# A change to a kernel

A Trainium2 kernel in Tile. Each change is traced through the code before it is run; then its result is given, and at the end why.

## The inputs

From the reference program:

~~~python
D_MODEL = 1024
BATCH = 1
SEQ = 1024
DEPTH = 1
DEC_BATCH = 1
DEC_SEQ = 1024
PAST_LEN = 128
GRID_W = 64
GLA_HEADS = 4
GLA_DK = 64
GLA_DV = 128
GLA_KEY = GLA_HEADS * GLA_DK
GLA_VAL = GLA_HEADS * GLA_DV
GLA_RANK = 16
GLA_TAU = 16.0
GLA_CHUNK = 64
POOL_GROUPS = 4
POOL_GC = 64
POOL_WIDTH = POOL_GROUPS * POOL_GC
POOL_WINDOWS = (2, 4, 8, 16)
NA_HEADS = 4
NA_HD = 64
NA_WIDTH = NA_HEADS * NA_HD
NA_WIN_R = 8
NA_WIN_C = 16
N_BRANCH = 3
D_FF = -(-8 * D_MODEL // (3 * 256)) * 256
DEEPNORM_ALPHA = (2 * DEPTH) ** 0.25
DEEPNORM_BETA = (8 * DEPTH) ** -0.25
LN_EPS = 1e-5
RMS_EPS = 1e-6
IN_SIZES = (GLA_KEY, GLA_KEY, GLA_VAL, GLA_VAL, 2 * GLA_RANK, POOL_WIDTH, 3 * NA_WIDTH, N_BRANCH * D_MODEL)
D_IN = sum(IN_SIZES)
IN_OFFSETS = [int(v) for v in np.cumsum(IN_SIZES)[:-1]]
kernel_name = 'hybrid_gla_pool_natten_encoder'
_first_inputs = setup_inputs
_narrow_inputs = setup_inputs
~~~

The reference program's inputs, by name, type and shape:

~~~text
x_prompt: float32 [1, 1024, 1024]
x_sample: float32 [1, 1024, 1024]
w_in: float32 [1, 1024, 5664]
gla_up_f: float32 [1, 16, 256]
gla_up_b: float32 [1, 16, 256]
gla_bias_f: float32 [1, 256]
gla_bias_b: float32 [1, 256]
gla_norm: float32 [1, 128]
pool_w: float32 [1, 4, 64, 64]
pool_scale: float32 [1, 256]
na_rpb: float32 [1, 4, 15, 31]
w_br_a: float32 [1, 512, 1024]
w_br_b: float32 [1, 256, 1024]
w_br_c: float32 [1, 256, 1024]
w_out: float32 [1, 1024, 1024]
ln1_g: float32 [1, 1024]
ln1_b: float32 [1, 1024]
w_gate: float32 [1, 1024, 2816]
w_up: float32 [1, 1024, 2816]
w_down: float32 [1, 2816, 1024]
ln2_g: float32 [1, 1024]
ln2_b: float32 [1, 1024]
~~~

## The kernel

This version passes the check below. Parts that the changes do not touch are left out, as marked.

~~~python
from collections import deque
import numpy as np
import concourse.bass as bass
import concourse.tile as tile
from concourse import mybir
F32 = mybir.dt.float32
F32R = mybir.dt.float32r
U32 = mybir.dt.uint32
AF = mybir.ActivationFunctionType
ALU = mybir.AluOpType
PSUM = bass.MemoryType.PSUM
DRAM = bass.MemoryType.DRAM
T = 1024
D = 1024
NK = 8
DFF = 2816
NF = DFF // 128
ALPHA = 2.0 ** 0.25
LN_EPS = 1e-5
# ... lines 20 to 29 stand in the diff
class Side:
    def __init__(self):
        self.q = deque()
        self.credit = 0.0
        self.rate = 0.0
    def attach(self, steps, over_us):
        self.q.extend(steps)
        self.rate = len(self.q) / max(over_us, 1e-6)
        self.credit = 0.0
    def tick(self, us):
        self.credit += us * self.rate
        while self.credit >= 1.0 and self.q:
            self.credit -= 1.0
            self.q.popleft()()
    def drain(self):
        while self.q:
            self.q.popleft()()
# ... lines 47 to 57 stand in the diff
    def bank(self, tag="m"):
# ... lines 59 to 106 stand in the diff
            j = 0
            c0 = c0 % 512
        else:
            i, j = k // u["per"], k % u["per"]
        return u["hi"][i][:, j, c0:c0 + n], u["lo"][i][:, j, c0:c0 + n]
    def chunk(self, us, fn, units=(), ahead=AHEAD):
        self.chunks.append(dict(us=us, fn=fn, units=list(units), ahead=ahead))
    def hook(self, fn):
        self.chunk(0.0, fn)
    def run(self):
        order = []
        t = 0.0
        seen = set()
        for c in self.chunks:
            c["t"] = t
# ... lines 122 to 131 stand in the diff
            c["fn"]()
# ... lines 133 to 145 stand in the diff
    def const_gla(self):
        nc, ins, ct, q = self.nc, self.ins, self.ct, self.nc.sync
        self.up = ct([128, 4, 128], "up", F32R)
        raw = self.page("upr")
        raw3 = raw.rearrange("p (h c) -> p h c", h=4)
        nc.vector.memset(raw, 0.0)
        self.zb = ct([128, 4], "zb")
        for i, n in enumerate("fb"):
            for r in range(3):
                q.dma_start(out=raw3[64 * i + 16 * r:64 * i + 16 * r + 16, :, 64 * i:64 * i + 64],
                            in_=ins["gla_up_" + n][0].rearrange("r (h d) -> r h d", h=4))
# ... lines 157 to 164 left out
        def fin():
            nc.scalar.copy(self.up, raw3)
            for p in (32, 96):
                sl = slice(p, p + 32)
                nc.vector.tensor_tensor(out=self.up[sl], in0=raw3[sl], in1=self.up[sl], op=ALU.subtract)
        return [fin]
    def const_gla2(self):
        nc, ins, ct, q = self.nc, self.ins, self.ct, self.nc.sync
# ... lines 173 to 183 left out
    def const_misc(self):
        nc, ins, ct, q = self.nc, self.ins, self.ct, self.nc.sync
# ... lines 186 to 203 left out
        nc, ins, ct, q = self.nc, self.ins, self.ct, self.nc.gpsimd
# ... lines 205 to 233 left out
            def f():
                b = self.bank("s")
                g = self.G[pr][hf][:, j0:j0 + 7, :]
                nc.tensor.matmul(b[:, 0:280], mt[:, 128:256], g.rearrange("p j c -> p (j c)"), start=True, stop=True)
                nc.vector.tensor_copy(g, b[:, 0:280].rearrange("p (j c) -> p j c", j=7))
                bc = lambda x: x.rearrange("p (o c) -> p o c", o=1).to_broadcast([128, 7, 40])
                nc.vector.copy_predicated(g, bc(outm[:, 40 * hf:40 * hf + 40]), bc(mt[:, 0:40]))
            return f
        return [mask] + [fin(pr, hf, j0) for pr in range(2) for hf in range(2) for j0 in (0, 7)]
    def xload(self, s, half, st, hs=(0, 1)):
# ... lines 244 to 264 left out
    def w_cols(self, name, c0, n, k0=0, nk=NK):
        return self.ins[name][0, k0 * 128:(k0 + nk) * 128, c0:c0 + n].rearrange("(k p) c -> p k c", p=128)
    def fm_product(self, b, u, xT, th, last=True):
        for k in range(NK):
            p = xT[k][th]
            self.mm3(b, self.w(u, k, 0, 128), (p.hi, p.lo), k == 0, k == NK - 1)
            if k == 3 or (last and k == 7):
                self.side.tick(12 * MM512)
    def fm_unit(self, S, c0, evac):
        u = self.unit(self.w_cols("w_in", c0, 128), [128, NK, 128])
        for th in range(2):
            def f(th=th):
                b = self.bank("m")
                self.fm_product(b, u, S.xT, th, False)
                evac(b, th)
                self.side.tick(12 * MM512)
            self.chunk(24 * MM512, f, [u])
    def tm_block(self, S, c0, evac):
        us = [self.unit(self.w_cols("w_in", c0, 256, 4 * i, 4), [128, 4, 256]) for i in range(2)]
        def part(tp):
# ... lines 285 to 295 left out
        for tp in range(4):
            self.chunk(24 * MM512, part(tp), us)
    def cv_lr(self, S):
        nc = self.nc
        S.lrT = [None, None]
        S.cv = self.dram.tile([T, 256], F32, tag="cv", name="cv")
        banks = {}
        ks = ((0, 3), (3, 3), (6, 2))
        for hf in range(2):
            if hf:
# ... lines 306 to 314 stand in the diff
                            if i == 0:
                                banks[t] = self.bank("m")
                            for kk in range(n):
                                k = k0 + kk
                                self.mm3(banks[t][:, 0:288], self.xt(S, k, t), self.w(u, kk, 0, 288), k == 0, k == NK - 1)
                            if i == 2:
                                self.cv_evac(S, banks.pop(t), t)
                        self.side.tick(2 * n * 3 * 0.123)
                    self.chunk(2 * n * 3 * 0.123, f, [u], 2.5)
    def cv_evac(self, S, b, t):
# ... lines 325 to 330 left out
        src = b[:, 256:288].rearrange("p (d r) -> p d r", d=2)
# ... lines 332 to 340 left out
        if t % 4 == 3:
            lrp = S.lrp
            def step():
                b2 = self.bank("s")
                for i in range(4):
                    sl = slice(i * 128, i * 128 + 128)
# ... lines 347 to 358 left out
        st = {}
# ... lines 360 to 441 left out
        def f(b, tp):
            p = self.page("v")
            self.nc.scalar.copy(p, b)
            S.v[pr].append(p)
# ... lines 446 to 448 left out
        def f(b, tp):
            t = self.page("ogt")
            nc.scalar.activation(t, b, AF.Tanh, scale=0.5)
            nc.vector.scalar_tensor_tensor(out=t, in0=t, scalar=1.0, in1=b, op0=ALU.add, op1=ALU.mult)
            t4 = t.rearrange("p (i c) -> p i c", c=128)
            g = self.gn.rearrange("p (o c) -> p o c", o=1).to_broadcast([128, 4, 128])
            nc.gpsimd.tensor_tensor(out=t4, in0=t4, in1=g, op=ALU.mult)
            S.og[pr].append(t)
# ... lines 457 to 460 left out
        st = {}
# ... lines 462 to 465 left out
            def f():
                b = self.bank("s")
                for j in range(4 * b_, 4 * b_ + 4):
                    nc.tensor.transpose(b[:, (j % 4) * 128:(j % 4) * 128 + 128], blk(S.k[h], j), self.ident)
                p = self.page("kt")
                nc.scalar.copy(p, b)
                st.setdefault("kt", []).append(p)
# ... lines 473 to 554 left out
        S.ya = [[None, None] for _ in range(4)]
        steps = []
# ... lines 557 to 586 left out
        steps = []
        S.yb = [[None, None] for _ in range(2)]
# ... lines 589 to 632 left out
        def f(b, th):
            p = self.page("cq")
            self.nc.scalar.activation(p, b, AF.Copy, scale=-0.125)
            S.cq[pr].append(p)
        return f
    def ck_evac(self, S, pr):
        def f(b, th):
            hi, lo = self.page("ckh", F32R), self.page("ckl", F32R)
            self.split_psum(b, hi, lo)
            S.ck[pr].append(Pair(hi, lo))
# ... lines 643 to 645 left out
        S.cvh = []
# ... lines 647 to 653 left out
        st = {}
        S.yc[pr] = [None, None]
# ... lines 656 to 754 left out
            def f():
                if g < 16:
                    score(g)
                    if g + 2 < 16:
                        prep(g + 2)
                if 0 <= g - 2 < 16:
                    transp(g - 2)
                if 0 <= g - 3 < 16:
                    pv(g - 3)
            return f
        return load, [lambda: (prep(0), prep(1))] + [step(g) for g in range(19)]
    def gate_branch(self, S, br, wname, nk, get_y, first, last):
        nc = self.nc
        per = 512 // (nk * 128)
        ub = None
        for f_ in range(NK):
            if f_ % per == 0:
                ub = self.unit(self.w_cols(wname, f_ * 128, 128 * per, 0, nk), [128, nk, 128 * per])
            ug = self.unit(self.w_cols("w_in", O_GATE + br * D + f_ * 128, 128), [128, NK, 128])
            for th in range(2):
                def f(f_=f_, th=th, ub=ub, ug=ug):
# ... lines 776 to 781 left out
                    ys = get_y()
# ... lines 783 to 792 left out
                    if last:
                        hi, lo = self.page("mh", F32R), self.page("ml", F32R)
                        nc.scalar.activation(hi, m, AF.Copy, scale=0.5)
                        nc.vector.scalar_tensor_tensor(out=lo, in0=m, scalar=0.5, in1=hi, op0=ALU.mult, op1=ALU.subtract)
                        S.m[f_][th] = Pair(hi, lo)
                        if f_ == NK - 1:
                            for k in range(NK):
                                S.xT[k][th] = None
                    if f_ == NK - 1 and th == 1:
                        ys.clear()
                self.chunk((24 + 3 * nk) * MM512, f, [ub, ug])
# ... lines 804 to 853 stand in the diff
            pgs = []
            for h in range(2):
                p = self.page("lnb")
                self.nc.gpsimd.dma_start(out=p, in_=self.ins[name + v][0:1, h * 512:(h + 1) * 512].to_broadcast([128, 512]))
                pgs.append(p)
            S.ln.append(pgs)
    def ln_stats(self, S, t, h):
        nc = self.nc
        if h == 0:
            S.bst[t] = self.tiny([128, 2, 6], "bst")
        nc.vector.bn_stats(out=S.bst[t][:, h, :], in_=S.acc[t][h])
        if h == 0:
            return
        mv = self.tiny([128, 3], "mv")
        nc.vector.bn_aggr(out=mv[:, 0:2], in_=S.bst.pop(t))
        nc.gpsimd.tensor_scalar(out=mv[:, 2:3], in0=mv[:, 1:2], scalar1=LN_EPS, scalar2=None, op0=ALU.add)
        nc.gpsimd.tensor_tensor(out=mv[:, 2:3], in0=mv[:, 2:3], in1=self.mhalf[:, 0:1], op=ALU.pow)
        S.mv[t] = mv
    def ln_norm(self, pgs, mv):
        for p in pgs:
            self.nc.vector.tensor_scalar(out=p, in0=p, scalar1=mv[:, 0:1], scalar2=mv[:, 2:3], op0=ALU.subtract, op1=ALU.mult)
    def ln1_step(self, S, t, ts):
        if t in ts:
            for h in range(2):
# ... lines 878 to 884 stand in the diff
            src = S.acc[4 * th + i][k // 4][:, (k % 4) * 128:(k % 4) * 128 + 128]
# ... lines 886 to 979 stand in the diff
            self.nc.vector.scalar_tensor_tensor(out=p, in0=p, scalar=S.mv[t][:, 0:1], in1=S.ln[0][h],
                                                op0=ALU.subtract, op1=ALU.mult)
    def ln2_norm(self, S, t, last):
        nc, mv = self.nc, S.mv[t]
        nc.vector.scalar_tensor_tensor(out=mv[:, 0:1], in0=mv[:, 0:1], scalar=-1.0, in1=mv[:, 2:3], op0=ALU.mult, op1=ALU.mult)
        for p in S.acc[t][1 if last else 0:]:
            nc.scalar.activation(p, p, AF.Identity, scale=mv[:, 2:3], bias=mv[:, 0:1])
    def ln2_out(self, S, s, t, last):
        nc = self.nc
        mv = S.mv.pop(t)
# ... lines 990 to 998 left out
        S.acc[t] = None
    def build(self):
        side, n = self.side, len(self.xs)
        Ss = [State() for _ in range(n)]
        for s, S in enumerate(Ss):
            self.sequence(Ss, s)
        self.run()
        side.drain()
    def start(self, S):
        nc = self.nc
        self.ident = self.ct([128, 128], "ident")
# ... lines 1010 to 1020 stand in the diff
        self.advance(0.5)
        for f in first[3:]:
            f()
        gate = self.tiny([128, 1], "gate", 1)
        nc.gpsimd.tensor_copy(gate, st[7, 1][:, 0:1])
        self.early = self.const_gla()
        self.more = self.const_na() + self.const_gla2()
        self.side.attach(self.xt_steps(S, 1, st), 11.0)
    def sequence(self, Ss, s):
        S, n, side, hook = Ss[s], len(self.xs), self.side, self.hook
        first, last = s == 0, s == n - 1
# ... lines 1032 to 1035 left out
        def after_cv():
            side.drain()
            steps = [f for z in zip(self.z_steps(S, 0), self.z_steps(S, 1)) for f in z]
            steps = [lambda: None] * 2 + steps
            if first:
                steps = self.early + steps + self.more
# ... lines 1042 to 1049 left out
        def na0():
            side.drain()
# ... lines 1052 to 1058 left out
        def na1():
            side.drain()
# ... lines 1061 to 1076 left out
        def g0():
            side.drain()
            side.attach(gla(0) + self.pool_steps(S) + [f for z in zip(self.z_steps(S, 2), self.z_steps(S, 3)) for f in z], 100.0)
        hook(g0)
        self.gate_branch(S, 2, "w_br_c", 2, lambda: S.yc, True, False)
        hook(side.drain)
# ... lines 1083 to 1085 left out
        self.tm_block(S, O_OG + 256, self.og_evac(S, 1))
        hook(lambda: side.attach(gla(1) + self.gla_y_steps(S), 98.0))
        self.gate_branch(S, 1, "w_br_b", 2, lambda: S.yb, False, False)
        hook(side.drain)
# ... lines 1090 to 1095 stand in the diff
            if not last:
                self.xload(s + 1, 0, st)
# ... lines 1098 to 1131 stand in the diff
        self.lr_steps = []
        self.c2, self.eq, self.ek = {}, {}, {}
        self.q = [[] for _ in range(4)]
        self.k = [[] for _ in range(4)]
        self.v = [[], []]
        self.og = [[], []]
        self.ya_tok = [[] for _ in range(4)]
        self.pseg = [None, None]
        self.cq = [[], []]
        self.ck = [[], []]
        self.yc = [None, None]
        self.m = [[None, None] for _ in range(NK)]
# ... lines 1144 to 1153 stand in the diff
    w2 = np.ones((128, 128), np.float32) + ident
    lt = (i[:, None] < i[None, :]).astype(np.float32)
    rev = -((i[:, None] // 32 == i[None, :] // 32) & (i[:, None] % 32 + i[None, :] % 32 == 31)).astype(np.float32)
    kc = np.arange(40)[None, :]
    outside = np.zeros((128, 80), np.float32)
    for hf in range(2):
        c0 = np.clip(32 * hf + i % 32 - 8, 0, 48)[:, None] - 24 * hf
        outside[:, 40 * hf:40 * hf + 40] = (kc < c0) | (kc >= c0 + 16)
    rc = np.zeros((128, 2, 16), np.float32)
    for g, w in enumerate((2, 4, 8, 16)):
        t = np.concatenate([np.arange(8), np.arange(T - 8, T)])
# ... lines 1165 to 1170 left out
def kernel(**inputs):
# ... lines 1172 to 1182 left out
    ys = [nc.dram_tensor(f"out_{i}", (1, T, D), _mybir.dt.float32, kind="ExternalOutput").ap() for i in range(2)]
# ... lines 1184 to 1187 left out
~~~

## The check

Each version is built for the chip and then run in the instruction-level simulator with its race detector on. The run must end, and the outputs must be finite and agree with the reference within bounds. A version can fail by a data race, a semaphore race, a deadlock, NaN or inf, wrong values, a read of memory that it has not written, or a refusal by the build. The simulator fills memory that was never written with NaN and refuses most reads of bytes that still belong to an earlier tile. Tile gives a tile its slot at its first write; tiles of one tag take their slots in the order in which the code first writes them, while other ready work may be reordered; a deadlock over slots is found when the kernel is built. The race detector takes semaphore waits and drains, with what follows from them, as order. Queue order serves between TensorE's matmuls and transposes, except in the row-tile case below; on another engine it does not order a compute instruction's write after an earlier compute instruction's read, whatever the distance. It also counts as data races, when nothing orders them, two engines on one PSUM bank and 32-partition quadrant, reads included; two matmuls from different row tiles of one tiling mode into one bank and quadrant; and two Pool instructions in which different Q7 cores both read or both write the same 16 partitions, the cores being counted from each operand's start partition. A wait on an engine's compute instruction covers its earlier compute instructions. Most reads of SBUF or PSUM bytes last written under another tensor's name are refused, padding included.

## Change 1, to the kernel above

~~~diff
--- before.py
+++ after.py
@@ -20,10 +20,12 @@
 RMS_EPS = 1e-6
 O_Q, O_K, O_V, O_OG, O_LR, O_PIN, O_CQ, O_CK, O_CV, O_GATE = 0, 256, 512, 1024, 1536, 1568, 1824, 2080, 2336, 2592
 BIG = 1e30
-MM512 = 0.216
-NPAGES = 88
-NRAW = 3
+MM512 = 0.227
+NPAGES = 94
+NRAW = 7
+NP = NF // 2
 AHEAD = 0.5
+PREP = 7.0
 class Pair:
     def __init__(self, hi, lo):
         self.hi, self.lo = hi, lo
@@ -47,11 +49,14 @@
 class Kernel:
     def __init__(self, tc, ins, xs, ys, pools):
         self.tc, self.nc, self.ins, self.xs, self.ys = tc, tc.nc, ins, xs, ys
-        self.const, self.pgp, self.rawp, self.small, self.ps, self.dram = pools
+        self.const, self.pgp, self.small, self.ps, self.dram = pools
         self.side = Side()
         self.order = []
+        self.raws = []
         self.n_dma = 0
+        self.n_prep = 0
         self.n_split = 0
+        self.n_done = 0
         self.chunks = []
     def page(self, name, dt=F32):
         return self.pgp.tile([128, 512], dt, tag="pg", name=name)
@@ -59,48 +64,80 @@
         return self.ps.tile([128, 512], F32, tag=tag, name="ps_" + tag)
     def tiny(self, shape, name, bufs=4):
         return self.small.tile(shape, F32, tag=name, name=name, bufs=bufs)
-    def mm3(self, out, a, b, start, stop):
+    def mm3(self, out, a, b, start, stop, **kw):
         mm = self.nc.tensor.matmul
-        mm(out, a[0], b[0], start=start, stop=False)
-        mm(out, a[0], b[1], start=False, stop=False)
-        mm(out, a[1], b[0], start=False, stop=stop)
+        mm(out, a[0], b[0], start=start, stop=False, **kw)
+        mm(out, a[0], b[1], start=False, stop=False, **kw)
+        mm(out, a[1], b[0], start=False, stop=stop, **kw)
     def split_psum(self, ps, hi, lo):
         self.nc.scalar.copy(hi, ps)
         self.nc.vector.tensor_tensor(out=lo, in0=ps, in1=hi, op=ALU.subtract)
     def unit(self, src, shape):
-        u = dict(src=src, shape=shape)
-        return u
-    def dma_unit(self, u):
-        _, a, b = u["shape"]
-        raw = self.rawp.tile([128, a, b], F32, tag="raw", name="raw")
-        if u.get("multi"):
-            for src, c0, n in u["src"]:
-                self.nc.sync.dma_start(out=raw[:, :, c0:c0 + n], in_=src)
-        else:
-            self.nc.sync.dma_start(out=raw, in_=u["src"])
-        u["raw"] = raw
-    def split_unit(self, u):
-        nc = self.nc
-        _, a, b = u["shape"]
+        _, a, b = shape
         per = max(1, 512 // b)
-        raw = u.pop("raw")
-        his, los = [], []
-        a0 = 0
-        while a0 < a:
+        raws = []
+        for a0 in range(0, a, per):
             n = min(per, a - a0)
             for b0 in range(0, b, 512):
                 w = min(512, b - b0)
-                hi = self.page("wh", F32R)
-                lo = self.page("wl", F32R)
-                hv = hi[:, 0:n * w].rearrange("p (a b) -> p a b", a=n)
-                lv = lo[:, 0:n * w].rearrange("p (a b) -> p a b", a=n)
-                rv = raw[:, a0:a0 + n, b0:b0 + w]
-                nc.scalar.copy(hv, rv)
-                nc.vector.tensor_tensor(out=lv, in0=rv, in1=hv, op=ALU.subtract)
-                his.append(hv)
-                los.append(lv)
-            a0 += n
-        u["hi"], u["lo"], u["per"], u["nb"] = his, los, per, (b + 511) // 512
+                if isinstance(src, list):
+                    part = [(x[:, a0:a0 + n, :], c0, c) for x, c0, c in src]
+                else:
+                    part = [(src[:, a0:a0 + n, b0:b0 + w], 0, w)]
+                raws.append(dict(src=part, n=n, w=w))
+        return dict(raws=raws, per=per, nb=(b + 511) // 512)
+    def quartet_units(self, src):
+        blocks = {}
+        for k, j in ((1, 1), (2, 1), (1, 2), (2, 2)):
+            ap = src(k, j)
+            n, w = ap.shape[1], ap.shape[2]
+            blocks[k, j] = dict(src=[(ap, 0, w)], n=n, w=w)
+        q = dict(blocks=blocks, tmp={})
+        use = {1: ((1, 1),), 2: ((2, 1),), 6: ((1, 1), (1, 2), (2, 2)), 5: (), 7: ((1, 2), (2, 2)), 4: ((2, 1),), 3: ((2, 2),)}
+        return {i: dict(raws=[blocks[x] for x in use[i]], q=q, i=i) for i in use}
+    def dma_raw(self, r):
+        raw = self.page("raw")[:, 0:r["n"] * r["w"]].rearrange("p (a b) -> p a b", a=r["n"])
+        for src, c0, n in r["src"]:
+            self.nc.sync.dma_start(out=raw[:, :, c0:c0 + n], in_=src)
+        r["raw"] = raw
+    def split(self, src, shape=None):
+        hi, lo = self.page("wh", F32R), self.page("wl", F32R)
+        if shape is not None:
+            n = shape * src.shape[2]
+            hi, lo = (x[:, 0:n].rearrange("p (a b) -> p a b", a=shape) for x in (hi, lo))
+        self.nc.scalar.copy(hi, src)
+        self.nc.vector.tensor_tensor(out=lo, in0=src, in1=hi, op=ALU.subtract)
+        return hi, lo
+    def prepare(self, u):
+        if "q" not in u:
+            return
+        q, i = u["q"], u["i"]
+        B = lambda k, j: q["blocks"][k, j]["raw"]
+        tmp, a = q["tmp"], q["blocks"][1, 1]["n"]
+        def comb(name, x, y):
+            p = self.page("wt").rearrange("p (a b) -> p a b", a=a)
+            self.nc.gpsimd.tensor_tensor(out=p, in0=x, in1=y, op=ALU.subtract)
+            tmp[name] = p
+            return p
+        if i == 6:
+            comb(6, B(2, 2), comb(5, B(1, 2), B(1, 1)))
+        elif i == 7:
+            comb(7, B(2, 2), B(1, 2))
+        elif i == 4:
+            comb(4, B(2, 1), tmp[6])
+        elif i != 5:
+            tmp[i] = B(*{1: (1, 1), 2: (2, 1), 3: (2, 2)}[i])
+    def split_unit(self, u):
+        if "q" in u:
+            q = u["q"]
+            src = q["tmp"][u["i"]]
+            u["op"] = self.split(src, q["blocks"][1, 1]["n"])
+            return
+        u["hi"], u["lo"] = [], []
+        for r in u["raws"]:
+            hi, lo = self.split(r.pop("raw"), r["n"])
+            u["hi"].append(hi)
+            u["lo"].append(lo)
     def w(self, u, k, c0, n):
         if u["nb"] > 1:
             i = k * u["nb"] + c0 // 512
@@ -122,10 +159,20 @@
             for u in c["units"]:
                 if id(u) not in seen:
                     seen.add(id(u))
-                    u["t"] = t
+                    u["t"] = t - u.get("lead", 0.0)
                     order.append(u)
             t += c["us"]
+        order.sort(key=lambda u: u["t"])
         self.order = order
+        known = {}
+        for u in order:
+            for r in u["raws"]:
+                if id(r) not in known:
+                    known[id(r)] = len(self.raws)
+                    r["users"] = 0
+                    self.raws.append(r)
+                r["users"] += 1
+            u["need"] = 1 + max([known[id(r)] for r in u["raws"]], default=-1)
         for c in self.chunks:
             if c["us"]:
                 self.advance(c["t"] + c["us"] + c["ahead"])
@@ -133,13 +180,33 @@
     def advance(self, upto):
         order = self.order
         while self.n_split < len(order) and order[self.n_split]["t"] <= upto:
-            self.fetch(self.n_split + 1)
-            self.split_unit(order[self.n_split])
+            u = order[self.n_split]
+            self.advance_prep(self.n_split + 1)
+            self.split_unit(u)
             self.n_split += 1
-        self.fetch(min(len(order), self.n_split + NRAW))
+            for r in u["raws"]:
+                r["users"] -= 1
+            while self.n_done < self.n_dma and not self.raws[self.n_done]["users"]:
+                self.n_done += 1
+        n = self.n_split
+        while n < len(order) and order[n]["t"] <= upto + PREP:
+            n += 1
+        self.advance_prep(n)
+        self.fetch(min(len(self.raws), self.n_done + NRAW))
+    def advance_prep(self, n):
+        while self.n_prep < n:
+            u = self.order[self.n_prep]
+            if "q" in u:
+                self.fetch(u["need"])
+                self.prepare(u)
+            elif self.n_prep == self.n_split:
+                self.fetch(u["need"])
+            else:
+                break
+            self.n_prep += 1
     def fetch(self, n):
         while self.n_dma < n:
-            self.dma_unit(self.order[self.n_dma])
+            self.dma_raw(self.raws[self.n_dma])
             self.n_dma += 1
     def ct(self, shape, name, dt=F32):
         return self.const.tile(shape, dt, tag=name, name=name)
@@ -306,9 +373,8 @@
                 self.hook(self.side.drain)
             for i, (k0, n) in enumerate(ks):
                 src = self.ins["w_in"][0, k0 * 128:(k0 + n) * 128, :]
-                u = dict(src=[(src[:, O_CV:O_CV + 256].rearrange("(k p) c -> p k c", p=128), 0, 256),
-                              (src[:, O_LR:O_LR + 32].rearrange("(k p) c -> p k c", p=128), 256, 32)],
-                         shape=[128, n, 288], multi=True)
+                u = self.unit([(src[:, O_CV:O_CV + 256].rearrange("(k p) c -> p k c", p=128), 0, 256),
+                               (src[:, O_LR:O_LR + 32].rearrange("(k p) c -> p k c", p=128), 256, 32)], [128, n, 288])
                 for j in range(2):
                     def f(i=i, j=j, k0=k0, n=n, u=u, hf=hf):
                         for t in (4 * hf + 2 * j, 4 * hf + 2 * j + 1):
@@ -804,50 +870,44 @@
     def wout(self, S, s):
         nc = self.nc
         S.acc = [[None, None] for _ in range(8)]
-        S.x1T = [[None, None] for _ in range(NK)]
-        S.st1 = {}
+        S.x1f = {}
+        S.xop = {i: [None] * 4 for i in range(1, 8)}
+        S.x1d = self.dram.tile([T, D], F32, tag="x1d", name="x1d")
+        S.x1e = self.dram.tile([T, D], F32, tag="x1e", name="x1e")
         banks = {}
         self.hook(lambda: self.ln_bcast(S, "ln1"))
-        for th in range(2):
-            for ch in range(2):
-                for i in range(4):
-                    src = self.ins["w_out"][0, i * 256:(i + 1) * 256, ch * 512:(ch + 1) * 512].rearrange("(k p) c -> p k c", p=128)
-                    u = self.unit(src, [128, 2, 512])
-                    def f(th=th, ch=ch, i=i, u=u):
-                        for tt in range(4):
-                            t = 4 * th + tt
-                            if i == 0:
-                                banks[tt] = self.bank("m")
-                                if ch == 0:
-                                    S.acc[t] = []
-                                p = self.page("acc")
-                                nc.sync.dma_start(out=p, in_=self.xs[s][0, t * 128:(t + 1) * 128, ch * 512:(ch + 1) * 512])
-                                S.acc[t].append(p)
-                            for kk in range(2):
-                                k = 2 * i + kk
-                                mp = S.m[k][th]
-                                sl = slice(tt * 128, tt * 128 + 128)
-                                self.mm3(banks[tt], (mp.hi[:, sl], mp.lo[:, sl]), self.w(u, kk, 0, 512), k == 0, k == NK - 1)
-                            if tt % 2 == 1:
-                                self.side.tick(12 * MM512)
-                            if i == 3:
-                                a = S.acc[t][ch]
-                                nc.vector.scalar_tensor_tensor(out=a, in0=a, scalar=ALPHA, in1=banks.pop(tt), op0=ALU.mult, op1=ALU.add)
-                        if i == 3 and ch == 1:
-                            for k in range(NK):
-                                S.m[k][th] = None
-                            nop = lambda: None
-                            ts = range(4 * th, 4 * th + 4)
-                            steps = [lambda t=t: self.ln1_step(S, t, ts) for t in range(4 * th, 4 * th + 5)]
-                            steps += [nop] if th == 0 else []
-                            trs = [lambda k=k: self.x1_transpose(S, k, th) for k in range(NK)]
-                            res = [lambda t=t: self.ln1_res(S, t) for t in ts]
-                            if th == 0:
-                                self.side.attach(steps + trs + res, 41.0)
-                            else:
-                                self.side.attach(steps, 7.0)
-                                self.late = [nop] * 4 + trs + res
-                    self.chunk(24 * MM512, f, [u])
+        for ch in range(2):
+            us = []
+            for i in range(4):
+                src = self.ins["w_out"][0, i * 256:(i + 1) * 256, ch * 512:(ch + 1) * 512].rearrange("(k p) c -> p k c", p=128)
+                us.append(self.unit(src, [128, 2, 512]))
+                us[-1]["lead"] = (0.5 if ch else 0.1) * (3 - i) * 24 * MM512
+            for t in range(8):
+                def f(ch=ch, t=t, us=us):
+                    th, tt = t // 4, t % 4
+                    b = self.bank("m")
+                    if ch == 0:
+                        S.acc[t] = []
+                    a = self.page("acc")
+                    nc.sync.dma_start(out=a, in_=self.xs[s][0, t * 128:(t + 1) * 128, ch * 512:(ch + 1) * 512])
+                    S.acc[t].append(a)
+                    sl = slice(tt * 128, tt * 128 + 128)
+                    for k in range(NK):
+                        mp = S.m[k][th]
+                        self.mm3(b, (mp.hi[:, sl], mp.lo[:, sl]), self.w(us[k // 2], k % 2, 0, 512), k == 0, k == NK - 1)
+                        if k % 2 == 1:
+                            self.side.tick(6 * MM512)
+                    nc.vector.scalar_tensor_tensor(out=a, in0=a, scalar=ALPHA, in1=b, op0=ALU.mult, op1=ALU.add)
+                    self.ln_stats(S, t, ch)
+                    if ch == 1 and t:
+                        self.ln_norm(S.acc[t - 1], S.mv.pop(t - 1))
+                    if ch == 1 and t == 4:
+                        self.side.attach([lambda k=k: self.x1_first(S, k) for k in range(NK)], 19.0)
+                    if ch == 1 and t == 7:
+                        self.ln_norm(S.acc[t], S.mv.pop(t))
+                        x2 = self.x1_second(S)
+                        self.side.attach([lambda: self.ln1_spill(S, 0)] + x2[:10] + [lambda: self.ln1_spill(S, 1)] + x2[10:], 20.0)
+                self.chunk(24 * MM512, f, us, 2.0)
     def ln_bcast(self, S, name):
         S.ln = []
         for v in ("_g", "_b"):
@@ -878,7 +938,7 @@
                 self.ln_stats(S, t, h)
         if t - 1 in ts:
             self.ln_norm(S.acc[t - 1], S.mv.pop(t - 1))
-    def x1_transpose(self, S, k, th):
+    def x1_page(self, S, k, th):
         nc = self.nc
         b = self.bank("s")
         for i in range(4):
@@ -886,94 +946,282 @@
             nc.tensor.transpose(b[:, i * 128:i * 128 + 128], src, self.ident)
         x = self.page("x1f")
         nc.scalar.activation(x, b, AF.Identity, scale=self.g1[:, k:k + 1], bias=self.b1[:, k:k + 1])
+        S.x1f[k, th] = x
+        return x
+    def x1_operand(self, S, i, k, src):
         hi, lo = self.page("x1h", F32R), self.page("x1l", F32R)
-        nc.scalar.copy(hi, x)
-        nc.vector.tensor_tensor(out=lo, in0=x, in1=hi, op=ALU.subtract)
-        S.x1T[k][th] = Pair(hi, lo)
-    def ln1_res(self, S, t):
-        nc = self.nc
-        for h in range(2):
+        self.nc.scalar.copy(hi, src)
+        self.nc.vector.tensor_tensor(out=lo, in0=src, in1=hi, op=ALU.subtract)
+        S.xop[i][k] = (hi, lo)
+    def x1_first(self, S, k):
+        self.x1_operand(S, 1 + k // 4, k % 4, self.x1_page(S, k, 0))
+    def x1_second(self, S):
+        f, tmp = S.x1f, {}
+        def comb(e, x, y, op):
+            p = self.page("x1s")
+            e.tensor_tensor(out=p, in0=x, in1=y, op=op)
+            return p
+        def s2(k):
+            def g():
+                a21, a22 = self.x1_page(S, k, 1), self.x1_page(S, k + 4, 1)
+                tmp[1, k] = comb(self.nc.vector, a21, a22, ALU.add)
+            return g
+        def s2b(k):
+            def g():
+                tmp[2, k] = comb(self.nc.vector, tmp[1, k], f[k, 0], ALU.subtract)
+                self.x1_operand(S, 6, k, tmp[2, k])
+            return g
+        def s1(k):
+            def g():
+                tmp[3, k] = comb(self.nc.vector, f.pop((k, 0)), f.pop((k, 1)), ALU.subtract)
+                self.x1_operand(S, 5, k, tmp.pop((1, k)))
+            return g
+        def s3(k):
+            def g():
+                self.x1_operand(S, 7, k, tmp.pop((3, k)))
+                tmp[4, k] = comb(self.nc.gpsimd, f.pop((k + 4, 0)), tmp.pop((2, k)), ALU.subtract)
+            return g
+        def s4(k):
+            def g():
+                self.x1_operand(S, 4, k, f.pop((k + 4, 1)))
+                self.x1_operand(S, 3, k, tmp.pop((4, k)))
+            return g
+        r = range(4)
+        first = [g for z in zip([s2(k) for k in r] + [lambda: None], [lambda: None] + [s2b(k) for k in r]) for g in z]
+        return first + [s1(k) for k in r] + [s3(k) for k in r] + [s4(k) for k in r]
+    def ln1_spill(self, S, th):
+        for t in range(4 * th, 4 * th + 4):
+            for h in range(2):
+                self.nc.sync.dma_start(out=S.x1d[t * 128:(t + 1) * 128, h * 512:(h + 1) * 512], in_=S.acc[t][h])
+            S.acc[t] = None
+    def ln1_res(self, S, t, h):
+        nc = self.nc
+        at = lambda d: d[t * 128:(t + 1) * 128, h * 512:(h + 1) * 512]
+        st = {}
+        def load():
+            st["p"] = self.page("res")
+            nc.sync.dma_start(out=st["p"], in_=at(S.x1d))
+        def scale():
+            p = st["p"]
+            nc.gpsimd.tensor_tensor(out=p, in0=p, in1=S.ln[0][h], op=ALU.mult)
+            nc.gpsimd.tensor_tensor(out=p, in0=p, in1=S.ln[1][h], op=ALU.add)
+        def store():
+            nc.sync.dma_start(out=at(S.x1e), in_=st.pop("p"))
+        return [load, scale, store]
+    USE = (1, 2, 6, 5, 7, 4, 3)
+    def product_order(self, n, first=1):
+        out = []
+        def emit(*x):
+            if x not in out and x[0] < n:
+                out.append(x)
+        for q in range(first):
+            emit(q, 1)
+            emit(q, 2)
+        for q in range(n):
+            if q == n - 1 and first == 1:
+                for i in (1, 5, 6, 2, 7, 3, 4):
+                    emit(q, i)
+                break
+            for i in (1, 2, 6, 5, 7):
+                emit(q, i)
+            emit(q + 1, 6 if (q + 1, 1) in out else 1)
+            emit(q, 4)
+            emit(q, 3)
+        return out
+    def strassen_banks(self, Q, i, tag="m"):
+        name = {1: "X", 6: "X", 7: "X", 4: "X", 2: "Z", 5: "W", 3: "W"}[i]
+        start = i in (1, 2, 5)
+        if start:
+            Q[name] = self.bank(tag)
+        return Q[name], start
+    def copy_out(self, b, name):
+        p = self.page(name)
+        self.nc.scalar.copy(p, b)
+        return p
+    def gate_up(self, S, at_end):
+        nc = self.nc
+        qs = []
+        for p in range(NP):
+            for n in ("w_gate", "w_up"):
+                src = lambda k, j: self.w_cols(n, (2 * p + j - 1) * 128, 128, 4 * k - 4, 4)
+                qs.append(dict(p=p, gate=n == "w_gate", ops=self.quartet_units(src)))
+        S.ad = [self.dram.tile([128, 4, 14, 128], F32, tag=f"a{p}", name=f"a{p}") for p in range(NP)]
+        si = {}
+        def out(Q, c, src):
+            if Q["gate"]:
+                p = src if src is not Q.get("X") else self.page("si")
+                nc.scalar.activation(p, src, AF.Silu)
+                si[Q["p"], c] = p
+            else:
+                p = si[Q["p"], c]
+                nc.vector.tensor_tensor(out=p, in0=p, in1=src, op=ALU.mult)
+        def add(page, b):
+            nc.vector.tensor_tensor(out=page, in0=page, in1=b, op=ALU.add)
+            return page
+        def product(n, Q, i):
+            def f():
+                b, start = self.strassen_banks(Q, i, "s" if n == 3 and i == 1 else "m")
+                wh, wl = Q["ops"][i]["op"]
+                for k in range(4):
+                    self.mm3(b, (wh[:, k, :], wl[:, k, :]), S.xop[i][k], start and k == 0, k == 3, skip_group_check=True)
+                    if k == 1:
+                        self.side.tick(6 * MM512)
+                Q["ops"][i].pop("op")
+                if i == 1:
+                    Q["s1"] = self.copy_out(b, "s1")
+                elif i == 2:
+                    out(Q, 11, add(Q.pop("s1"), Q.pop("Z")))
+                elif i == 6:
+                    Q["u2"] = self.copy_out(b, "u2")
+                elif i == 7:
+                    u3 = self.copy_out(b, "u3")
+                    out(Q, 22, add(u3, Q["W"]))
+                elif i == 4:
+                    out(Q, 21, Q["X"])
+                    Q.pop("X")
+                elif i == 3:
+                    out(Q, 12, add(Q.pop("u2"), Q.pop("W")))
+                    if not Q["gate"]:
+                        p = Q["p"]
+                        steps = self.a_steps(S, p, {c: si.pop((p, c)) for c in (11, 12, 21, 22)})
+                        if p < 8:
+                            r = [self.ln1_res(S, p, h) for h in range(2)]
+                            steps += [r[0][0], r[1][0], r[0][1], r[1][1], r[0][2], r[1][2]]
+                        self.side.attach(steps, 30.0)
+                self.side.tick(6 * MM512)
+            return f
+        for j, (n, i) in enumerate(self.product_order(2 * NP, 4)):
+            if j == 8:
+                self.hook(self.side.drain)
+            if (n, i) == (2 * NP - 1, 6):
+                self.hook(at_end)
+            self.chunk(12 * MM512, product(n, qs[n], i), [qs[n]["ops"][i]], 5.0)
+    def a_steps(self, S, p, a):
+        nc = self.nc
+        tmp = {}
+        def comb(x, y, op):
+            t = self.page("as")
+            nc.vector.tensor_tensor(out=t, in0=x, in1=y, op=op)
+            return t
+        def operand(i):
+            def f():
+                if i == 1:
+                    src = a[11]
+                elif i == 2:
+                    src = a[12]
+                elif i == 6:
+                    tmp[1] = comb(a[21], a[22], ALU.add)
+                    src = tmp[2] = comb(tmp[1], a[11], ALU.subtract)
+                elif i == 5:
+                    src = tmp.pop(1)
+                elif i == 7:
+                    src = comb(a.pop(11), a.pop(21), ALU.subtract)
+                elif i == 4:
+                    src = a.pop(22)
+                else:
+                    src = comb(a.pop(12), tmp.pop(2), ALU.subtract)
+                tmp["o", i] = self.split(src)
+            return f
+        def store(i):
+            def f():
+                o = 2 * self.USE.index(i)
+                for j, x in enumerate(tmp.pop(("o", i))):
+                    nc.sync.dma_start(out=S.ad[p][:, :, o + j, :], in_=x.bitcast(F32).rearrange("p (t c) -> p t c", t=4))
+            return f
+        nop = lambda: None
+        return [g for z in zip([operand(i) for i in self.USE] + [nop], [nop] + [store(i) for i in self.USE]) for g in z]
+    def down(self, S, s, last, before_last, on_tail, finish):
+        nc = self.nc
+        def row(p):
+            w = self.ins["w_down"][0]
+            return lambda k, j: w[(2 * p + k - 1) * 128:(2 * p + k) * 128, (j - 1) * 512:j * 512].rearrange("p (o c) -> p o c", o=1)
+        parts = [[0]] + [[i, i + 1] for i in range(1, NP, 2)]
+        qs = []
+        before = MM512 * 21 * 4
+        for part in parts:
+            ops = [self.quartet_units(row(p)) for p in part]
+            for j, i in enumerate(self.USE):
+                for o in ops:
+                    o[i]["lead"] = before * 0.8 * (7 - j) / 7
+            before = MM512 * 21 * 4 * len(part)
+            for t in range(4):
+                qs.append(dict(part=part, t=t, ops=ops, first=part is parts[0], last=part is parts[-1], end=t == 3))
+        def load(Q):
+            def f():
+                if Q["first"]:
+                    for t in (Q["t"], Q["t"] + 4):
+                        S.acc[t] = [self.page("acc") for _ in range(2)]
+                        for h in range(2):
+                            nc.sync.dma_start(out=S.acc[t][h], in_=S.x1e[t * 128:(t + 1) * 128, h * 512:(h + 1) * 512])
+                Q["a"] = []
+                for p in Q["part"]:
+                    pgs = []
+                    for g in range(4):
+                        n = 4 if g < 3 else 2
+                        pg = self.page("a", F32R)[:, 0:n * 128].rearrange("p (o c) -> p o c", o=n)
+                        nc.sync.dma_start(out=pg.bitcast(F32), in_=S.ad[p][:, Q["t"], 4 * g:4 * g + n, :])
+                        pgs.append(pg)
+                    Q["a"].append(pgs)
+            return f
+        def late(f=None):
+            if pend:
+                pend.popleft()()
+            if f is not None:
+                pend.append(f)
+        pend = deque()
+        def add(Q, t, h, b, e=None):
             a = S.acc[t][h]
-            nc.gpsimd.tensor_tensor(out=a, in0=a, in1=S.ln[0][h], op=ALU.mult)
-            nc.gpsimd.tensor_tensor(out=a, in0=a, in1=S.ln[1][h], op=ALU.add)
-    def ffn(self, S, s, before_last, on_tail, finish):
-        nc = self.nc
-        parts = [[2 * p, 2 * p + 1] for p in range(NF // 2 - 2)] + [list(range(NF - 4, NF))]
-        S.a = {}
-        prev = None
-        first = [True] * 16
-        def gu(f_, th, ug, uu):
+            if Q["first"] and e is None:
+                nc.vector.scalar_tensor_tensor(out=a, in0=a, scalar=ALPHA, in1=b, op0=ALU.mult, op1=ALU.add)
+            else:
+                (e or nc.vector).tensor_tensor(out=a, in0=a, in1=b, op=ALU.add)
+        def product(Q, i):
             def f():
-                bg = self.bank("m")
-                bu = self.bank("m")
-                for b, u in ((bg, ug), (bu, uu)):
-                    self.fm_product(b, u, S.x1T, th, b is bg)
-                    if b is bg:
-                        x = self.page("si")
-                        nc.scalar.activation(x, bg, AF.Silu)
-                nc.vector.tensor_tensor(out=x, in0=x, in1=bu, op=ALU.mult)
-                hi, lo = self.page("ah", F32R), self.page("al", F32R)
-                nc.scalar.copy(hi, x)
-                nc.vector.tensor_tensor(out=lo, in0=x, in1=hi, op=ALU.subtract)
-                S.a[f_, th] = Pair(hi, lo)
-                self.side.tick(12 * MM512)
-                if f_ == NF - 1:
-                    for k in range(NK):
-                        S.x1T[k][th] = None
-            return f
-        def down_group(part, uds, t, c):
-            def f():
-                b = self.bank("s")
-                n = len(part)
-                for i, f_ in enumerate(part):
-                    p = S.a[f_, t // 4]
-                    sl = slice((t % 4) * 128, (t % 4) * 128 + 128)
-                    self.mm3(b, (p.hi[:, sl], p.lo[:, sl]), self.w(uds[i], 0, c * 512, 512), i == 0, i == n - 1)
-                a = S.acc[t][c]
-                i = 2 * t + c
-                if first[i]:
-                    first[i] = False
-                    nc.vector.scalar_tensor_tensor(out=a, in0=a, scalar=ALPHA, in1=b, op0=ALU.mult, op1=ALU.add)
-                else:
-                    nc.vector.tensor_tensor(out=a, in0=a, in1=b, op=ALU.add)
-                if c == 1 and t % 4 == 3:
-                    for f_ in part:
-                        S.a.pop((f_, t // 4))
+                n = len(Q["part"])
+                b, start = self.strassen_banks(Q, i)
+                o = 2 * self.USE.index(i)
+                for j in range(n):
+                    pg = Q["a"][j][o // 4]
+                    self.mm3(b, (pg[:, o % 4, :], pg[:, o % 4 + 1, :]), [x[:, 0, :] for x in Q["ops"][j][i]["op"]],
+                             start and j == 0, j == n - 1, skip_group_check=True)
+                t = Q["t"]
+                if i == 1:
+                    Q["s1"] = self.copy_out(b, "s1")
+                elif i == 2:
+                    add(Q, t, 0, Q.pop("Z"))
+                    add(Q, t, 0, Q.pop("s1"), nc.vector)
+                elif i == 6:
+                    Q["u2"] = self.copy_out(b, "u2")
+                elif i == 5:
+                    add(Q, t + 4, 1, Q["W"])
+                elif i == 7:
+                    u3 = self.copy_out(b, "u3")
+                    late(lambda: add(Q, t + 4, 1, u3, nc.vector))
+                elif i == 4:
+                    late()
+                    add(Q, t + 4, 0, Q.pop("X"))
+                    if Q["last"]:
+                        finish(t + 4)
+                elif i == 3:
+                    late()
+                    add(Q, t, 1, Q.pop("W"))
+                    add(Q, t, 1, Q.pop("u2"), nc.vector if Q["last"] else nc.gpsimd)
+                    if Q["last"]:
+                        finish(t)
                 self.side.tick(3 * n * MM512)
             return f
-        for pi, part in enumerate(parts):
-            groups = []
-            if prev is not None:
-                groups = [down_group(prev[0], prev[1], t, c) for t in range(8) for c in range(2)]
-            us = [[self.unit(self.w_cols(n, f_ * 128, 128), [128, NK, 128]) for n in ("w_gate", "w_up")] for f_ in part]
-            todo = [(fi, th) for fi in range(len(part)) for th in range(2)]
-            if pi == 0:
-                todo.sort(key=lambda x: x[1])
-            gi = 0
-            for i, (fi, th) in enumerate(todo):
-                if pi == 0 and i == 1:
-                    self.hook(lambda: (self.side.drain(), self.side.attach(self.late, 10.0)))
-                if pi == 0 and i == 2:
-                    self.hook(self.side.drain)
-                if pi == len(parts) - 1 and i == len(todo) - 1:
-                    self.hook(before_last)
-                self.chunk(48 * MM512, gu(part[fi], th, *us[fi]), us[fi])
-                n = min(len(groups), len(groups) * (i + 1) // 4)
-                while gi < n:
-                    self.chunk(3 * len(prev[0]) * MM512, groups[gi], prev[1])
-                    gi += 1
-            uds = [self.unit(self.ins["w_down"][0, f_ * 128:(f_ + 1) * 128, :].rearrange("p (o c) -> p o c", o=1), [128, 1, 1024])
-                   for f_ in part]
-            prev = (part, uds)
-        part, uds = prev
-        self.hook(on_tail)
-        for t in range(8):
-            for c in range(2):
-                g = down_group(part, uds, t, c)
-                def f(g=g, t=t, c=c):
-                    g()
-                    finish(t, c)
-                self.chunk(3 * len(part) * MM512, f, uds, 2.5)
+        yield load(qs[0])
+        loaded = 1
+        for n, i in self.product_order(len(qs)):
+            Q = qs[n]
+            while loaded < len(qs) and loaded <= n + 1:
+                self.hook(load(qs[loaded]))
+                loaded += 1
+            if Q["last"] and i == 1 and Q["t"] == 0:
+                self.hook(before_last)
+            if Q["last"] and i == 5 and Q["end"]:
+                self.hook(on_tail)
+            self.chunk(3 * len(Q["part"]) * MM512, product(Q, i), [o[i] for o in Q["ops"]], 2.0)
     def ln2_pre(self, S, t):
         for h in (0, 1) if t == 7 else (0,):
             p = S.acc[t][h]
@@ -1010,11 +1258,11 @@
         nc.scalar.dma_start(out=self.ident, in_=self.ins["c_ident"])
         st = {}
         self.xload(0, 0, st, (0,))
-        self.fetch(1)
+        self.fetch(2)
         self.xload(0, 0, st, (1,))
-        self.fetch(2)
+        self.fetch(4)
         self.xload(0, 1, st)
-        self.fetch(3)
+        self.fetch(NRAW)
         first = self.xt_steps(S, 0, st)
         for f in first[0:3]:
             f()
@@ -1090,6 +1338,7 @@
         self.gate_branch(S, 0, "w_br_a", 4, lambda: S.ya, False, True)
         self.wout(S, s)
         st, post = {}, []
+        order = [0, 4, 1, 5, 2, 6, 3, 7]
         def before_last():
             side.drain()
             self.ln_bcast(S, "ln2")
@@ -1098,34 +1347,37 @@
         def on_tail():
             if not last:
                 self.xload(s + 1, 1, st)
-                side.attach(self.xt_steps(Ss[s + 1], 0, st) + self.xt_steps(Ss[s + 1], 1, st), 36.0)
-        def finish(t, c):
-            self.ln_stats(S, t, c)
-            if c == 1:
-                if 0 < t < 7:
-                    self.ln2_norm(S, t - 1, last)
-                if 1 < t < 7:
-                    self.ln2_out(S, s, t - 2, last)
-                if t == 7:
-                    post.extend([lambda: (self.ln2_norm(S, 6, last), self.ln2_out(S, s, 5, last)),
-                                 lambda: (self.ln2_norm(S, 7, last), self.ln2_out(S, s, 6, last)),
-                                 lambda: self.ln2_out(S, s, 7, last)])
-        def finish_last(t, c):
-            if c == 0 and t:
-                self.ln2_norm(S, t - 1, last)
-            if c == 1 and t == 7:
-                self.ln2_out(S, s, t - 1, last)
-            self.ln_stats(S, t, c)
-            if c == 1:
-                self.ln2_pre(S, t)
-                if 0 < t < 7:
-                    self.ln2_out(S, s, t - 1, last)
-                if t == 7:
-                    self.ln2_out(S, s, t, last)
-        self.ffn(S, s, before_last, on_tail, finish_last if last else finish)
+                side.attach(self.xt_steps(Ss[s + 1], 0, st), 9.0)
+        def finish(t):
+            if t > 3:
+                return
+            def stats(t):
+                self.ln_stats(S, t, 0)
+                self.ln_stats(S, t, 1)
+                if last:
+                    self.ln2_pre(S, t)
+            steps = [lambda: stats(t), lambda: stats(t + 4),
+                     lambda: self.ln2_norm(S, t, last), lambda: self.ln2_norm(S, t + 4, last),
+                     lambda: self.ln2_out(S, s, t, last), lambda: self.ln2_out(S, s, t + 4, last)]
+            if t < 3:
+                side.attach(steps, 9.0)
+            else:
+                post.extend(steps)
+        def finish_last(t):
+            if t not in (3, 7):
+                finish(t)
+                return
+            self.ln_stats(S, t, 0)
+            self.ln_stats(S, t, 1)
+            self.ln2_pre(S, t)
+            self.ln2_norm(S, t, last)
+            self.ln2_out(S, s, t, last)
+        down = self.down(S, s, last, before_last, on_tail, finish_last if last else finish)
+        self.gate_up(S, next(down))
+        list(down)
         hook(side.drain)
         if not last:
-            hook(lambda: side.attach(post, 8.0))
+            hook(lambda: side.attach(post + self.xt_steps(Ss[s + 1], 1, st), 20.0))
 class State:
     def __init__(self):
         self.xT = [[None, None] for _ in range(NK)]
@@ -1144,10 +1396,10 @@
         self.mv, self.bst = {}, {}
 def encoder_kernel(tc, ins, xs, ys):
     with tc.tile_pool(name="const", bufs=1) as const, tc.tile_pool(name="pg", bufs=NPAGES) as pgp, \
-            tc.tile_pool(name="raw", bufs=NRAW) as rawp, tc.tile_pool(name="small", bufs=4) as small, \
+            tc.tile_pool(name="small", bufs=4) as small, \
             tc.tile_pool(name="ps", bufs=4, space=PSUM) as ps, tc.tile_pool(name="dr", bufs=2, space=DRAM) as dram:
         with tc.manual_schedule():
-            Kernel(tc, ins, xs, ys, (const, pgp, rawp, small, ps, dram)).build()
+            Kernel(tc, ins, xs, ys, (const, pgp, small, ps, dram)).build()
 def shape_constants():
     i = np.arange(128)
     ident = np.eye(128, dtype=np.float32)
~~~

### Trace

1. The diff, hunk by hunk.
- Constants: `MM512` 0.227, `NPAGES` 94, `NRAW` 7, new `NP` and `PREP`.
- `Kernel`: the raw pool goes, and raws become pages of tag "pg". New are `quartet_units`, `prepare` and `split`. `mm3` passes keywords on.
- `run`/`advance`/`advance_prep`/`fetch`: units are sorted by time less lead, and raws are counted by users.
- `cv_lr`: goes through `unit` with a list source.
- `wout`: loop order becomes ch outer, t inner. `ln_stats` and `ln_norm` move into the chunk. New DRAM tiles x1d and x1e.
- `x1_page` to `ln1_res`: Winograd sums of x1, with a spill to DRAM.
- `gate_up`, `a_steps`, `down`: seven-product blocks in PSUM banks X, Z and W; activations pass through DRAM tiles a0 to a10.
- `start`, `sequence`, `finish`: fetch counts, and LN2 order over t and t+4.
- Pools: the raw pool is removed.

2. SBUF space. The old raw slot was the largest unit, [128, 8, 128] fp32, which is 4096 bytes. Three make 12288 bytes, and 88 pages of 2048 make 180224, so 192512 in all. The new total is 94 * 2048 = 192512. Equal, so this closes.

3. Is the algebra right? `comb(5, B12, B11)` is T1, `comb(6, B22, T1)` is T2, `comb(7, B22, B12)` is T3, and `comb(4, B21, T2)` is -T4. On the x1 side, S1 = a21+a22, S2 = S1-a11, S3 = a11-a21 and S4 = a12-S2. Bank X gathers P1, P6, P7 and -A22·T4, read as s1, u2, u3 and C21. W gathers P5, then P3. C11 = P1+P2, C22 = u3+P5 and C12 = u2+P5+P3. All four are right, and in `down` the ALPHA scaling falls on the first addition into each of the four acc pages.

4. PSUM accumulation: X starts with `start` at product 1 over 128 partitions and 512 columns, and products 6, 7 and 4 use start False. The Trainium skill's PSUM page says a matmul without first_mm adds where the bit is set, and the start matmul set the whole bank. The read between groups is synchronised through the tile. Z and W are other tiles. Closed.

5. Banks in `gate_up`: the first eight products are (0,1),(0,2),(1,1),(1,2),(2,1),(2,2),(3,1),(3,2). X0, X1 and X2 hold three "m" banks and each Z uses the fourth briefly; X3 goes to "s". Later X_q, W_q, X_{q+1} and Z_{q+1} make four at most. Closed for slots.

6. Are the x1 operands written before use? `x1_first` is attached after chunk t = 4 at 8/19 steps per µs. Chunks 5 to 7 tick 12 times 1.362 µs, giving 6.88, so six steps. The last two join 24 more steps at 26/20 per µs. Product (0,1) ticks 2.72 µs, which is three steps, so k = 6 and 7 are written before (0,2) reads `xop[2]`. `if j == 8: self.hook(self.side.drain)` completes the rest before (0,6). Closed.

7. Pages at a tight place, inside `down` where the load for the next part occurs at (Q3,1): acc 16, a pages 4+8+8 = 20, old operands 28, new operands for five of seven products 20, u2 and u3 2, raws and combinations about 5. This is about 91, below 94. In `gate_up`, xop takes 56 and ln 4, with roughly 27 others in flight. Tight, but no excess appears.

8. The DMA of `pg.bitcast(F32)` into F32R pages: the data were rounded by `split` before the store, and source and destination are both F32, so there is no cast on the SP queue. The DMA page ties casting to SWDGE, and the bitcast avoids it. Whether the builder wants an F32R producer is not shown.

9. `wout` and the small pool. The new chunk calls `self.ln_stats(S, t, ch)` inside `for ch in range(2): ... for t in range(8):`. The unchanged `ln_stats` has `if h == 0: S.bst[t] = self.tiny([128, 2, 6], "bst")`, and `tiny` has `bufs=4`. Does every earlier bst tile end before the fifth is written?

Trips by hand:
- ch 0, t 0: bst[0] created, `bn_stats` writes `[:, 0, :]`, then `return`. Slot 1 of 4 is held.
- ch 0, t 1, 2, 3: bst[1] to bst[3]. Four of four are held.
- ch 0, t 4: bst[4] is first written by `bn_stats` and needs a fifth slot.
- The first release is at ch 1, t 0: `bn_aggr(out=mv[:, 0:2], in_=S.bst.pop(t))`, after `bn_stats` has written `S.bst[0][:, 1, :]`.

Between the two stand the matmuls and evacuations of ch 0, t 5 to 7 and ch 1, t 0. The bst tile of t 0 cannot be released sooner, because its half 1 has statistics only then.

10. Did the old order have this? There `ln1_step` ran `for h in range(2): ... self.ln_stats(S, t, h)`, so one bst lived at a time and four slots were ample. The old LN2 `finish(t, c)` also ran c inside t. The new LN2 `stats(t)` calls both halves together. Only `wout` splits the halves over eight tokens blocks, and neither `tiny` nor `ln_stats` appears in the diff.

11. Could reordering rescue it? In the code's order on VectorE, `bn_stats` of ch 0, t 4 stands before the `scalar_tensor_tensor` of ch 1, t 0, its `bn_stats` and its `bn_aggr`. The whole kernel is traced under `with tc.manual_schedule():`, whose name and the hand-placed side steps point to instructions kept in their written order. VectorE's queue is strict FIFO by the TensorE page. Kept so, the fifth first write waits for a read queued behind it on the same engine: a cycle over slots. If ready work could pass the blocked write, `bn_aggr` of t 0 does not depend on bst[4] and the cycle would open. How far `manual_schedule` permits that is not printed, so this is the remaining doubt.

12. The "mv" tag: `ln_stats` makes mv only at h = 1, and `ln_norm(S.acc[t - 1], S.mv.pop(t - 1))` follows one trip later, so two live. In LN2, t and t+4 plus a pending pair make at most four. Closed.

13. Order in `finish`: the last quartet's order 1,5,6,2,7,3,4 puts 3 before 4. For t = 3 the non-last case extends `post`, which is attached after the drain, and the last case calls each t separately. `late()` in product 3 adds u3 before either. Closed.

14. DRAM reads: x1e for p < 8 is stored by side steps spread over 30 µs while a pair of quartets lasts 38 µs, long before `load`. The a10 stores are attached at the end of `gate_up` and spread over 30 µs, while parts before the last take far longer. Closed.

15. Weighing: the algebra, banks, pages and DRAM order hold. The bst tag needs eight live tiles in four slots, met at the fifth token block of the first column half in `wout`. With instructions kept in written order, the build should find a slot deadlock there, ahead of anything in `gate_up`. The doubt is only whether the scheduler lets later VectorE work pass.

Verdict before the run: it deadlocks (chance of passing: 20 in 100).

### Result

The version deadlocked.

~~~text
DeadlockException: Deadlock detected!
Tile bst_6712 (needed by I-6713, InstBNStats from kernel.py::924) is waiting for a slot of tag 'bst' (without tag= or offset=, a tile's tag is its name) of pool 'small' (bufs=4); all of that tag's slots are held by bst_6592, bst_6622, bst_6652, bst_6682.
If the tiles on a line above must be live at the same time, raise bufs= for their tag or give some of them another tag.
  line 1436, in kernel: with _tile.TileContext(nc) as tc:
~~~

## Trying a fix

Step 9 found this: bst_6712, wanted by the InstBNStats I-6713, is the fifth token block's tile in `wout`, and bst_6592, bst_6622, bst_6652 and bst_6682 hold the four slots. All eight must live across the column halves, so the tag needs eight slots.

~~~diff
--- before.py
+++ after.py
@@ -921,5 +921,5 @@
         nc = self.nc
         if h == 0:
-            S.bst[t] = self.tiny([128, 2, 6], "bst")
+            S.bst[t] = self.tiny([128, 2, 6], "bst", 8)
         nc.vector.bn_stats(out=S.bst[t][:, h, :], in_=S.acc[t][h])
         if h == 0:
~~~

Eight slots hold the eight tiles of the first column half, and the second half frees one per token block, so the cycle closes nowhere in `wout`; LN2 needs one at a time. Four more tiles of 48 bytes per partition, padding aside, are small, though the constants' total is not printed. The larger risk is a fault hidden behind this one: the page count in `gate_up` and `down` comes near 94, and no later part has been scheduled yet. Chance of passing: 66 in 100.

The patched version gave wrong values.

~~~text
output 0 (1, 1024, 1024): relative error 4.057e-06 (under 2e-2 is asked for); farthest at (0, 890, 300): -7.727766036987305 for -7.727472305297852
output 1 (1, 1024, 1024): relative error 1.851e-01 (under 2e-2 is asked for); farthest at (0, 952, 991): 8.462650299072266 for 37.94465637207031
~~~

### A second try, on top of the first

The slot deadlock is gone; eight slots sufficed, and a fault it hid now shows. Output 0 agrees, output 1 does not. Row 952 is in token block 7 and column 991 in half 1, so `finish_last(7)` is suspect. `ln2_pre` treats both halves when t is 7: half 1 already holds (p - mean) times the LN2 gain. The change then calls `ln2_norm` for t 7 too, which rescales `S.acc[7][1]` and subtracts the mean again. The old `finish_last` called `ln2_norm(S, t - 1, last)` only at c 0, thus for t 0 to 6, and went from `ln2_pre` straight to `ln2_out` for t 7. The left-out `ln2_out` likely finishes block 7 itself. The repair must skip `ln2_norm` there; blocks 0 to 6 still need it.

~~~diff
--- before.py
+++ after.py
@@ -1371,5 +1371,6 @@
             self.ln_stats(S, t, 1)
             self.ln2_pre(S, t)
-            self.ln2_norm(S, t, last)
+            if t != 7:
+                self.ln2_norm(S, t, last)
             self.ln2_out(S, s, t, last)
         down = self.down(S, s, last, before_last, on_tail, finish_last if last else finish)
~~~

Block 7 of the last sequence again gets statistics, `ln2_pre` on both halves and `ln2_out`, as before the change, while block 3 keeps `ln2_norm`. Blocks 4 to 6 pass through `finish`, untouched. No tile or slot is added. A relative error of 0.185 fits one wrong half block out of sixteen, and output 0 at 4.057e-06 clears the shared algebra. The remaining doubt is another error in output 1 under the largest one. Chance of passing: 94 in 100.

The patched version passed the check.

The first run removed the deadlock and the second confirms both patches by values, though not on a chip. Together they cure both faults. The first gives up the space of four more small tiles; the second omits only a wrong call for block 7 of the last sequence, and no overlap goes. The second try's "likely" about `ln2_out` guesses at left-out lines; the pass agrees with it without showing them.

## Why change 1 failed

The rule, from the message, is that tiles live at the same time need as many slots of their tag. `ln1_step` had run both halves of one t together, so one such tile was live there at a time.

The second fault has its own rule: within one layer norm, the mean may be taken from a page only once. For t = 7 `ln2_pre` centres both halves, so `ln2_norm` may follow it only for other blocks.

On a chip. The build stops while the instructions are being ordered, so no program exists and nothing reaches a chip.

The trace in hindsight. Step 9 decided the first run, with the right cause and the right tile. Step 7's "about 5" for raws and combinations decides nothing; the patched version was built and passed with `NPAGES` = 94, so the pages fit. Step 10's "neither `tiny` nor `ln_stats` appears in the diff" is false as worded: `tiny` stands there as an unchanged line and calls of `ln_stats` are added; what holds is that the diff changes neither definition. Step 11 left open whether `manual_schedule` lets later VectorE work pass; the deadlock shows it did not free a slot here. Step 13 closed `finish` on its order alone. It noted that "the last case calls each t separately" but did not compare the new call of `ln2_norm` at t = 7 with `ln2_pre`, which treats that block differently. That missed the second fault, which the deadlock hid.

To carry over. When a loop interchange separates the call that creates a small tile from the call that last reads it, count how many of its tag are live at once and compare with the `bufs` of the unchanged helper. When calls of helpers are regrouped, check each special index, such as t = 7, against what each helper has already done to its pages.
